# A change to a kernel

A Trainium2 kernel in raw Bass. Each change is traced through the code before it is run; then its result is given, and at the end why.

## The inputs

From the reference program:

~~~python
D_MODEL = 1024
BATCH = 1
SEQ = 512
DEPTH = 2
N_MIXERS = 2
ROPE_THETA = 10000.0
EPS = 1e-6
Q_BLOCK = 128
NEG_INF = -1e30
MAX_POS_OFFSET = 1024
DA_HEAD_DIM = 64
DA_HEADS = D_MODEL // (2 * DA_HEAD_DIM)
MLA_HEADS = 16
MLA_NOPE = 64
MLA_ROPE = 32
MLA_V = 64
MLA_Q_RANK = 384
MLA_KV_RANK = 256
N_GROUPS = 4
EXPERTS_PER_GROUP = 8
TOP_K = 2
EXPERT_FF = 256
kernel_name = "hybrid_diffattn_mla_hmoe_adaln"
~~~

The reference program's inputs, by name, type and shape:

~~~text
x: float32 [1, 512, 1024]
c: float32 [1, 1024]
positions: int32 [1, 512]
ada_w: float32 [2, 1024, 6144]
ada_b: float32 [2, 6144]
norm_mix: float32 [2, 1024]
norm_ffn: float32 [2, 1024]
da_w_qkv: float32 [1, 1024, 3072]
da_q_norm: float32 [1, 64]
da_k_norm: float32 [1, 64]
da_lambda_q1: float32 [1, 64]
da_lambda_k1: float32 [1, 64]
da_lambda_q2: float32 [1, 64]
da_lambda_k2: float32 [1, 64]
da_subln: float32 [1, 128]
da_w_o: float32 [1, 1024, 1024]
mla_w_in: float32 [1, 1024, 672]
mla_q_a_norm: float32 [1, 384]
mla_kv_a_norm: float32 [1, 256]
mla_w_uq: float32 [1, 384, 1536]
mla_w_ukv: float32 [1, 256, 2048]
mla_q_nope_norm: float32 [1, 64]
mla_q_pe_norm: float32 [1, 32]
mla_k_nope_norm: float32 [1, 64]
mla_k_pe_norm: float32 [1, 32]
mla_w_o: float32 [1, 1024, 1024]
moe_w_group: float32 [2, 1024, 4]
moe_b_group: float32 [2, 4]
moe_w_router: float32 [2, 1024, 32]
moe_b_router: float32 [2, 4, 8]
moe_w1: float32 [2, 4, 8, 1024, 256]
moe_w3: float32 [2, 4, 8, 1024, 256]
moe_w2: float32 [2, 4, 8, 256, 1024]
~~~

## The kernel

This version passes the check below. Parts that the changes do not touch are left out, as marked.

~~~python
import math
from contextlib import ExitStack
import concourse.bass as bass
from concourse import mybir
# ... lines 5 to 10 stand in the diff
P = 128
D = 1024
S = 512
T = S // P
C = D // P
EPS = 1e-6
NEG = -1e30
# ... lines 18 to 24 left out
QR, KVR = 384, 256
QRC, KVC = QR // P, KVR // P
G, EPG, E, FF = 4, 8, 32, 256
CAP = 64
PAIRS = E // 2
OVER = 2 * CAP
LEVELS = -(-(S - CAP) // OVER)
TAILS = 2 * S // CAP
NPAIR = PAIRS + TAILS
LAST = PAIRS - 1
# ... lines 35 to 44 stand in the diff
ADA_SLOTS = (4, 5, 12, 13)
FIRST_SLOTS = (4, 5, 12, 13, 14, 15, 0, 1)
NH = 512
TRI_STEP = S - P
TRI = (T - 1) * TRI_STEP + S
V_SHIFT, V_SCALE, V_GATE = 0, 1, 2
# ... lines 51 to 57 left out
        self.eng, self.sem, self.n = eng, sem, 0
    def link(self, instruction):
        self.n += 1
        instruction.then_inc(self.sem, 1)
        self.eng.wait_ge(self.sem, self.n)
# ... lines 63 to 85 left out
    before = AHEAD + sum(2 if m % 3 < 2 else 1 for m in range(n))
    return range(before, before + (2 if n % 3 < 2 else 1))
def ring_plan(A):
# ... lines 89 to 95 left out
    first = [ada_unit(u, FIRST_SLOTS[u]) for u in range(AHEAD)] + qkv_units(0)
# ... lines 97 to 103 left out
    second = [(("in", c0 // 3), w_in[:, c0:c1, :], c1 - c0, ("lat", 2 * T)) for c0, c1 in ((0, 3), (3, 6), (6, 8))]
# ... lines 105 to 109 left out
    second = [(key, src, k, n % RING, free) for n, (key, src, k, free) in enumerate(second)]
    second[6:6] = [(("ukv", k), ukv[:, k:k + 1, :], 1, 3 * RING - KVC + k, None) for k in range(KVC)]
    return first, second
def build(nc, A, out):
    stack = ExitStack()
    with stack:
        enter = stack.enter_context
        def sb(name, shape, dt=F32):
            return enter(nc.sbuf_tensor(name, shape, dt))
        sems = {}
        def sem(name):
            if name not in sems:
                sems[name] = enter(nc.semaphore("s_" + name))
            return sems[name]
# ... lines 124 to 129 left out
        X = sb("X", [P, T, D])
        AHS = sb("AHS", [P, RING * UNIT])
        RA, RH, SCR = (AHS[:, n * 4096:(n + 1) * 4096] for n in range(3))
        RV = sb("RV", [P, 4096])
        RQK = sb("RQK", [P, RING * UNIT])
        PS = sb("PS", [P, 3072])
        GM = sb("GM", [P, D])
# ... lines 137 to 143 stand in the diff
        WGR = sb("WGR", [P, C, NR])
        RT = sb("RT", [P, T, 4, ROPE])
        small = sb("small", [P, 1184])
        idx = sb("idx", [P, NPAIR], I32)
# ... lines 148 to 162 left out
        kept = sm(PACK_KEPT)
        at = [0]
# ... lines 165 to 173 left out
        NRM, ADB, bgrs = packed(2, 2, C), packed(2, 6, C), packed(2, NR)
        subc, qnc, knc, qan, kvan = packed(1), packed(1), packed(1), packed(QRC), packed(KVC)
        assert at[0] == PACK_KEPT
        MODC = sm(2, 6, C)
        GC = sm(4, C)
# ... lines 179 to 190 left out
        Wt = sm(T, 2)
        th = sm(LEVELS)
        i8 = sm(EPG)
        i32f = sm(E)
        first = sm(E)
        wslot = sm(NPAIR)
# ... lines 197 to 204 left out
        def view(region, at, *shape):
            v = region[:, at:at + math.prod(shape)]
            if len(shape) == 2:
                return v.rearrange("p (a b) -> p a b", a=shape[0])
            if len(shape) == 3:
                return v.rearrange("p (a b c) -> p a b c", a=shape[0], b=shape[1])
            if len(shape) == 4:
                return v.rearrange("p (a b c d) -> p a b c d", a=shape[0], b=shape[1], c=shape[2])
            return v
# ... lines 214 to 238 left out
        xo = view(GM, 0, D)
        xgT = [view(RV, 2048 + 1024 * b, C, P) for b in range(2)]
        ysb = [view(PS, 1024 * b, D) for b in range(2)]
# ... lines 242 to 254 stand in the diff
        def turned_pair(t):
            return SCR[:, t * P:t * P + 2 * TRI].rearrange("p (a n) -> p a n", a=2)[:, :, 0:(t + 1) * TRI_STEP].rearrange(
                "p a (k q) -> p a k q", k=t + 1)[:, :, :, 0:P]
        def turned_keys(a, k):
            return SCR[:, TRI * a + k * (TRI_STEP + P):TRI * a + k * TRI_STEP + S]
        bank = [RQK[:, :].rearrange("p (s n) -> p s n", s=RING), ring, AHS[:, :].rearrange("p (s n) -> p s n", s=RING)]
        RING_BANK = 1
# ... lines 262 to 264 left out
        PB = [PP[n // 2][:, n % 2, :] for n in range(8)]
# ... lines 266 to 268 left out
        for l in range(2):
# ... lines 270 to 278 left out
            for n in range(PAIRS):
                for k in range(6):
                    slot = (RING, 0, 2 * RING)[n % BANKS] + (k if n % BANKS != RING_BANK else (first_slot[l] + k) % RING)
# ... lines 282 to 293 left out
        def _(sp):
            def load_x(src, t):
                sp.dma_start(X[:, t, :], src[t * P:(t + 1) * P, :]).then_inc(sem(f"xl{t}"), 16)
            def stream(l):
                for n, (src, k, slot, held) in enumerate(plan[l]):
                    if l == 0 and 2 <= n < 2 + T:
                        load_x(A["x"][0], n - 2)
                    if l == 1 and n == 0:
                        sp.wait_ge(sem("xl1"), 32)
                    if l == 1 and n == 3:
                        for t in range(2, T):
                            sp.dma_start(Y[t], y_rows[0][t]).then_inc(sem(f"xl{t}"), 16)
                    if l == 1 and n == 6:
                        sp.wait_ge(sem("xc"), T)
                    if held:
                        sp.wait_ge(sem(held[0]), held[1])
                    cols = src.shape[-1]
                    dst = unit(slot)[:, 0:k * cols].rearrange("p (k n) -> p k n", k=k)
                    sp.dma_start(dst, src).then_inc(s_w[slot], 16)
            def free_scores(l, k):
                sp.wait_ge(sem("sc"), 32 * (l + 1))
            def free_ring(l, k):
                name, value = moe_holder[l][(first_slot[l] + k) % RING]
                sp.wait_ge(sem(name), value)
            def free_projected(l, k):
                if k < 2:
                    sp.wait_ge(*((sem("mla_kv"), 4 * T) if l else (sem("wo"), 2 * T)))
# ... lines 321 to 327 stand in the diff
                    w, e = (w1, w3, w2)[k // 2], n + PAIRS * (k % 2)
                    if n < BANKS:
                        (free_scores, free_ring, free_projected)[n](l, k)
                    else:
                        sp.wait_ge(sem("aby"[k // 2]), PAIRS * l + n - BANKS + 1)
                    sp.dma_start(dst(k), w[l][e]).then_inc(s_w[arrival[l][("moe", n, k)][0]], 16)
            for l in range(2):
                stream(l)
                if l:
                    sp.wait_ge(sem("sc"), 32 + 8)
                    sp.wait_ge(sem("xw"), 16 * T)
# ... lines 339 to 345 stand in the diff
                    j = 2 * i + b
                    e = sp.value_load(CTL[0:1, bass.ds(j + 1, 1)], min_val=0, max_val=E - 1)
                    for m, (w, pair_done, tile_done) in enumerate(((w1, "a", "oab"), (w3, "b", "oab"), (w2, "y", "oy"))):
                        if b or not isinstance(i, int):
                            sp.wait_ge(sem(f"{tile_done}{l}"), j)
                        else:
                            sp.wait_ge(sem(pair_done), PAIRS * l + BETWEEN - 1)
# ... lines 353 to 357 left out
                with sp.If(0 < tails):
                    sp.wait_ge(sem(f"oy{l}"), tails)
                    sp.sem_inc(sem("sp_turns"), 1)
# ... lines 361 to 363 left out
            for t in range(T):
                sp.wait_ge(sem("res"), 2 * T + t + 1)
                sp.dma_start(out[t * P:(t + 1) * P, :], X[:, t, :]).then_inc(sem("out"), 16)
            sp.wait_ge(sem("out"), 16 * T)
        @block.tensor
        def _(pe):
            mm = nc.tensor.matmul
            def take(l, *key):
                slot, value = arrival[l][key]
                pe.wait_ge(s_w[slot], value)
# ... lines 374 to 409 left out
            def keep_busy(bank, n):
                for _ in range(n):
                    mm(PB[bank][:, 0:P], ident[:, :], ident[:, :], start=True, stop=True)
# ... lines 413 to 440 left out
                wait(pe, sem("oe"), i - 1)
# ... lines 442 to 458 left out
                    wait(pe, sem("omla"), g - 1)
# ... lines 460 to 475 left out
            def project_out(l):
# ... lines 477 to 489 left out
                        pe.wait_ge(sem("omla"), 8)
# ... lines 491 to 496 left out
                def logits(t):
# ... lines 498 to 516 left out
                logits(1)
                keep_busy(3, 7)
                transpose_x(k1, 3)
# ... lines 520 to 541 stand in the diff
                last.then_inc(done, 1)
            def turn_pair(l, n):
                b, m = n % 2, PAIRS * l + n
                pe.wait_ge(sem(f"gath{b}"), 16 * (PAIRS // 2 * l + n // 2 + 1))
# ... lines 546 to 565 left out
            def expert_step(l, n):
                tiles = ((0, CAP, 0), (CAP, 2 * CAP, 1))
                b, m, w = n % 2, PAIRS * l + n, stored(l, n)
                def arrived(k):
                    for e in range(2):
                        slot, value = arrival[l][("moe", n, 2 * k + e)]
                        pe.wait_ge(s_w[slot], value)
# ... lines 573 to 575 left out
                wait(pe, sem("sil"), m)
                into_hidden(PB[2], b, w, 0, tiles).then_inc(sem("a"), 1)
# ... lines 578 to 583 stand in the diff
                wait(pe, sem("hT"), m)
                turn_hidden(sem("ht"))
# ... lines 586 to 589 left out
            def overflow_tile(l, i, b):
                j, tiles = 2 * i + b, ((0, OVER, 0),)
                w = stored(l, BETWEEN + 1)
                if not b and isinstance(i, int):
                    pe.wait_ge(sem("xA"), PAIRS * l + BETWEEN + 1)
                    pe.wait_ge(sem("xD"), PAIRS * l + BETWEEN + 1)
                    pe.wait_ge(sem("yD"), PAIRS * l + BETWEEN)
# ... lines 597 to 617 left out
            def experts(l):
                turn_pair(l, 0)
                for n in range(BETWEEN):
                    expert_step(l, n)
                pe.wait_ge(sem("ctl"), l + 1)
                tails = pe.value_load(CTL[0:1, 0:1], min_val=0, max_val=TAILS)
                def overflow(i, b):
                    overflow_tile(l, i, b)
                overflow_steps(pe, tails, overflow)
                for n in range(BETWEEN, PAIRS):
                    expert_step(l, n)
                for t in range(T if l else 0):
                    mix_last(1, t)
# ... lines 631 to 739 left out
            pe.wait_ge(sem("oe"), 32)
# ... lines 741 to 749 left out
        def _(act):
# ... lines 751 to 753 left out
            act.dma_start(kept, A["kept"]).then_inc(sem("kept"), 16)
# ... lines 755 to 771 left out
            def modulate(k, t):
# ... lines 773 to 775 left out
                for c in range(C // 2):
                    last = fn(HT[:, c, t * P:(t + 1) * P], PB[2 * t][:, c * P:(c + 1) * P], ACT.Identity,
                              bias=MODC[:, l, 3 * w + V_SHIFT, c:c + 1], scale=GC[:, k, c:c + 1])
# ... lines 779 to 845 left out
                       scale=inv[:, i % 4, 0:1]).then_inc(sem("oe"), 1)
# ... lines 847 to 859 left out
                    act.wait_ge(sem("oe"), 32)
# ... lines 861 to 904 left out
            def mla():
# ... lines 906 to 931 left out
                def output(g):
                    act.wait_ge(sem("av"), 32 + 4 * g + 4)
                    fn(OTM[:, g, :], PB[6 + g % 2][:, :], ACT.Identity).then_inc(sem("omla"), 1)
# ... lines 935 to 950 left out
                    if i:
                        attend(i - 1)
# ... lines 953 to 964 stand in the diff
                              bias=MODC[:, l, 3 + V_SHIFT, c:c + 1], scale=GC[:, 2 * l + 1, c:c + 1])
                last.then_inc(done, 1)
# ... lines 967 to 983 left out
            def overflow_tile(l, i, b):
                j = 2 * i + b
                act.wait_ge(sem(f"oturn{l}"), 2 * j + 1)
                if not b and isinstance(i, int):
                    act.wait_ge(sem("b"), PAIRS * l + BETWEEN)
# ... lines 989 to 999 left out
            def experts(l):
                modulate_pair(l, 0)
                for n in range(BETWEEN):
                    expert_step(l, n)
                    modulate_pair(l, n + 1)
                act.wait_ge(sem("ctl"), l + 1)
                tails = act.value_load(CTL[0:1, 0:1], min_val=0, max_val=TAILS)
                def overflow(i, b):
                    overflow_tile(l, i, b)
                overflow_steps(act, tails, overflow)
                fn(sd[:, 7:8], eps, ACT.Silu)
                for n in range(BETWEEN, PAIRS):
                    expert_step(l, n)
                    if n < LAST:
                        modulate_pair(l, n + 1)
                load_rows(l)
# ... lines 1016 to 1045 left out
        def _(dve):
# ... lines 1047 to 1049 left out
            tt, ts, stt, red = v.tensor_tensor, v.tensor_scalar, v.scalar_tensor_tensor, v.tensor_reduce
            def over(ap, axis, n):
                ap = ap.unsqueeze(axis)
                shape = list(ap.shape)
                shape[axis] = n
                return ap.broadcast_to(shape)
            v.memset(eps, EPS).then_inc(sem("tables"), 1)
            def ada(u):
                slot, value = arrival[0][("ada", u)]
# ... lines 1059 to 1067 left out
                        dve.wait_ge(sem("kept"), 16)
# ... lines 1069 to 1131 left out
            def da_attention():
                def weigh(i):
                    t, b = i % T, i % 2
                    L = (t + 1) * P
                    dve.wait_ge(sem("exp"), i + 1)
                    wait(dve, sem("oe"), i - 3)
                    link(v.reciprocal(inv[:, i % 4], ls[:, b]))
                    link(stt(cross[:, b:b + 1], ls[:, b, 0:1], lam[:, 3:4], inv[:, i % 4, 1:2], ALU.mult, ALU.mult))
                    stt(pr[b][:, 0, 0:L], pr[b][:, 1, 0:L], cross[:, b:b + 1], pr[b][:, 0, 0:L], ALU.mult,
                        ALU.add).then_inc(sem("p"), 1)
# ... lines 1142 to 1163 left out
            def residual(l, t):
                if l:
                    dve.wait_ge(sem(f"xl{t}"), 48)
                for n in range(2):
                    m = 8 * l + 2 * t + n
                    dve.wait_ge(sem("wo"), m + 1)
                    tmp = view(PS, 1024 + NH * n, NH)
                    cols = slice(n * NH, (n + 1) * NH)
                    tt(tmp, PB[2 * t + n][:, :], GM[:, cols], ALU.mult).then_inc(sem("oev"), 1)
# ... lines 1173 to 1191 left out
            def add_row(t, k):
                dve.wait_ge(sem(f"xl{t}"), 32)
                link(tt(X[:, t], X[:, t], Y[t][:, k], ALU.add))
            def update(t):
# ... lines 1196 to 1283 stand in the diff
                for k in range(5):
                    sh, new = 1 << k, incl[:, k % 2]
                    v.tensor_copy(new[:, 0:sh], cur[:, 0:sh])
                    link(tt(new[:, sh:], cur[:, sh:], cur[:, 0:E - sh], ALU.add))
                    cur = new
# ... lines 1289 to 1319 stand in the diff
                link(tt(o16, o16, over(i32f, 1, TAILS), ALU.mult))
                link(red(tailf[:, 1:], o16, AX.X, ALU.add))
                link(v.tensor_copy(tailf[:, 0:1], cur[:, E - 1:E]))
                v.tensor_copy(CTL[:, :], tailf[0:1, :]).then_inc(sem("ctl"), 1)
# ... lines 1324 to 1341 left out
            def expert_step(l, n):
                m = PAIRS * l + n
                dve.wait_ge(sem("b"), m + 1)
# ... lines 1345 to 1350 stand in the diff
                    dve.wait_ge(sem("iota"), 2 * l + 2)
                    spread(hot_last, tokf[:, n:n + 1])
                dve.wait_ge(sem("y"), m + 1)
                wait(dve, sem(f"scat{n % 2}"), 16 * (SCATS[n % 2] * l + n // 2))
# ... lines 1355 to 1360 stand in the diff
                dve.wait_ge(sem(f"oturn{l}"), 2 * j + 1)
                if not b and isinstance(i, int):
                    dve.wait_ge(sem("b"), PAIRS * l + BETWEEN)
# ... lines 1364 to 1372 left out
                rows_out(0, wci[:, 0:1], sem(f"oyD{l}"))
                dve.wait_ge(sem(f"oyD{l}"), j + 1)
                v.memset(wci[:, 1:2], 0.0)
# ... lines 1376 to 1382 stand in the diff
                tails = dve.value_load(CTL[0:1, 0:1], min_val=0, max_val=TAILS)
                def overflow(i, b):
                    overflow_tile(l, i, b)
                overflow_steps(dve, tails, overflow)
                for n in range(BETWEEN, PAIRS):
                    expert_step(l, n)
                if l:
                    dve.wait_ge(sem("xl0"), 64)
                    link(tt(X[:, 0], X[:, 0], Y[0][:, 0], ALU.add))
                    link(tt(X[:, 0], X[:, 0], Y[0][:, 1], ALU.add))
                    dve.wait_ge(sem("mix"), T + 1)
                    add_mixed(0, (2, 3)).then_inc(sem("xc"), 1)
                    dve.wait_ge(sem("xc"), T + 1)
                    v.memset(wci[:, 1:2], 0.0).then_inc(sem("res"), 1)
                    for t in range(1, T):
                        add_last(1, t)
                        add_sums(t).then_inc(sem("res"), 1)
            def latent_rows(t):
                o = [PB[2 * (t % 2)], PB[2 * (t % 2) + 1]]
                dve.wait_ge(sem("lsd"), t + 1)
                v.reciprocal(rs[:, 4:7], sd[:, 4:7]).then_inc(sem("lrs"), 1)
# ... lines 1404 to 1406 left out
                ts(LT_[:, QR:], o[1][:, 0:KVR], rs[:, 5:6], None, ALU.mult).then_inc(sem("ln"), 1)
# ... lines 1408 to 1512 left out
            def tables():
# ... lines 1514 to 1516 left out
                red(lam[:, 0:2], lp, AX.X, ALU.add).then_inc(sem("tables"), 1)
# ... lines 1518 to 1523 left out
                for part in (PI_A, PI_B, PI_C):
                    link(stt(ang, kk, -part, ang, ALU.mult, ALU.add))
                ts(ang, ang, math.pi * (1 - 1e-7), -math.pi * (1 - 1e-7), ALU.min, ALU.max).then_inc(sem("tables"), 1)
                dve.wait_ge(sem("sin"), 1)
# ... lines 1528 to 1533 stand in the diff
                link(tt(cs, cs, cs, ALU.mult))
                link(ts(cs, cs, -2.0, 1.0, ALU.mult, ALU.add))
# ... lines 1536 to 1570 left out
            gate(1)
            experts(1)
# ... lines 1573 to 1579 stand in the diff
            pool.wait_ge(sem("pool"), 1)
            g.affine_select(out=ident[:, :], in_=ident[:, :], compare_op=ALU.not_equal, fill=1.0, base=0,
                            pattern=[[-1, P]], channel_multiplier=1).then_inc(sem("const"), 1)
            g.affine_select(out=tri[:, :], in_=tri[:, :], compare_op=ALU.is_gt, fill=0.0, base=0,
                            pattern=[[1, P]], channel_multiplier=-1).then_inc(sem("const"), 1)
            g.affine_select(out=mneg[:, :], in_=mneg[:, :], compare_op=ALU.is_ge, fill=MASK, base=0,
# ... lines 1586 to 1591 stand in the diff
            g.iota(i16f, [[1, TAILS]], base=0, channel_multiplier=0, allow_small_or_imprecise_dtypes=True)
            g.iota(first, [[CAP, 2], [P, PAIRS]], base=0, channel_multiplier=0, allow_small_or_imprecise_dtypes=True)
            g.iota(th, [[OVER, LEVELS]], base=CAP, channel_multiplier=0, allow_small_or_imprecise_dtypes=True).then_inc(sem("pool"), 1)
            pool.wait_ge(sem("pool"), 2)
            def router_weights(l):
                pool.dma_start(WGR[:, :, :], A["router"][l]).then_inc(sem("wgr"), 16)
# ... lines 1598 to 1600 left out
            def gate_out(l, w):
                pool.wait_ge(sem("mod"), 6 * l + 3 * w + V_GATE + 1)
                pool.dma_start(mod_d[2 * l + w].rearrange("(p c) -> p c", c=C), MODC[:, l, 3 * w + V_GATE]).then_inc(sem("mo"), 16)
# ... lines 1604 to 1615 left out
            def layer(l):
                pool.wait_ge(sem("av"), 32 * (l + 1))
                g.iota(iota_p.rearrange("p (a b c d) -> p a b c d", a=2, b=2, c=8), [[64, 2], [32, 2], [1, 8], [8, 4]], base=0,
# ... lines 1619 to 1624 stand in the diff
                    pool.wait_ge(sem("pool"), 3)
                    for m in range(2):
                        pool.dma_start(y_d[m].rearrange("(a p) n -> p a n", p=P),
                                       GF[:, :].unsqueeze(1).broadcast_to([P, 2 * T, D])).then_inc(sem("mo"), 16)
# ... lines 1629 to 1638 left out
                def gather_pair(n):
                    if n < PAIRS:
                        b, q = n % 2, PAIRS // 2 * l + n // 2
                        wait(pool, sem("xgt"), PAIRS * l + n - 1 if n >= 2 else 0)
                        wait(pool, sem(f"gath{b}"), 16 * q)
                        gather(xg[b], idx[:, n:n + 1], sem(f"gath{b}"))
# ... lines 1645 to 1648 left out
                def scatter_pair(n):
                    b, q = n % 2, n // 2
                    wait(pool, sem(f"scat{1 - b}"), 16 * (SCATS[1 - b] * l + q + b))
                    pool.wait_ge(sem("yD"), PAIRS * l + n + 1)
                    scatter(b, row[:, n:n + 1], sem(f"scat{b}"))
                def overflow(i, b):
# ... lines 1655 to 1657 left out
                    else:
                        g.tensor_copy(ci[:, 0:1], idx[:, bass.ds(PAIRS + j, 1)])
                        g.tensor_copy(ci[:, 1:2], row[:, bass.ds(PAIRS + j, 1)]).then_inc(sem(f"gi{l}"), 1)
# ... lines 1661 to 1668 left out
                    settle()
                pool.wait_ge(sem("idx"), 2 * l + 1)
# ... lines 1671 to 1680 stand in the diff
                tails = pool.value_load(CTL[0:1, 0:1], min_val=0, max_val=TAILS)
                overflow_steps(pool, tails, overflow)
# ... lines 1683 to 1685 left out
                g.iota(token_row, [[1, S]], base=0, channel_multiplier=0,
                       allow_small_or_imprecise_dtypes=True).then_inc(sem("iota"), 1)
# ... lines 1688 to 1693 left out
                if l == 0:
                    router_weights(1)
                    for t in range(T):
                        pool.wait_ge(sem("xc"), t + 1)
                        pool.dma_start(x_d[t * P:(t + 1) * P, :], X[:, t, :]).then_inc(sem("xw"), 16)
# ... lines 1699 to 1703 left out
def kernel(**inputs):
# ... lines 1705 to 1716 left out
    laid = {n: np.ascontiguousarray(inputs[n]) for n in _INS}
    ada = np.asarray(inputs["ada_w"]).reshape(2, D, 6, P, C)
# ... lines 1719 to 1725 stand in the diff
         one["mla_q_a_norm"].reshape(QRC, P).T, one["mla_kv_a_norm"].reshape(KVC, P).T], axis=1), dtype=np.float32)
# ... lines 1727 to 1733 stand in the diff
        arrays["in_" + name] = a
        A[name] = nc.dram_tensor("in_" + name, a.shape, mybir.dt.from_np(a.dtype), kind="ExternalInput").ap()
# ... lines 1736 to 1739 left out
~~~

## The check

Each version is built for the chip and then run in the instruction-level simulator with its race detector on. The run must end, and the outputs must be finite and agree with the reference within bounds. A version can fail by a data race, a semaphore race, a deadlock, NaN or inf, wrong values, a read of memory that it has not written, or a refusal by the build. The simulator fills memory that was never written with NaN and refuses most reads of bytes that still belong to an earlier tile.

## Change 1, to the kernel above

~~~diff
--- before.py
+++ after.py
@@ -5,6 +5,8 @@
 F32 = mybir.dt.float32
 BF16 = mybir.dt.bfloat16
 I32 = mybir.dt.int32
+U32 = mybir.dt.uint32
+F16 = mybir.dt.float16
 ALU = mybir.AluOpType
 ACT = mybir.ActivationFunctionType
 AX = mybir.AxisListType
@@ -35,10 +37,11 @@
 BETWEEN = 9
 SCATS = (LAST + 1) // 2, LAST // 2
 NOWHERE = 1 << 20
-NR = G + E
+NR = E + 2 * G
+NCOL = NR // EPG
 UNIT = 2048
 AHEAD = 8
-PACK_KEPT = 4 * C + 12 * C + 2 * (G + E) + 3 + QRC + KVC
+PACK_KEPT = 4 * C + 12 * C + 2 * NR + 3 + QRC + KVC
 PACK_EARLY = 2 * DH + 2 * ROPE + 4 * DH + DH // 2 + ROPE // 2
 RING = 6
 BANKS = 3
@@ -137,7 +140,8 @@
         GF = sb("GF", [P, D])
         ident = sb("ident", [P, P])
         tri = sb("tri", [P, P])
-        ones = sb("ones", [P, P])
+        trib = sb("trib", [P, P], BF16)
+        onesb = sb("onesb", [P, P], BF16)
         mneg = sb("mneg", [P, P])
         identb = sb("identb", [P, P], BF16)
         maskb = sb("maskb", [P, P], BF16)
@@ -242,13 +246,35 @@
         sil = view(PS, 2048, FF)
         hid = view(PS, 2048 + FF, 2, P)
         hidT = view(PS, 2048 + 2 * FF, 2, P)
-        MS = view(SCR, 3840, T + 1, E)
-        iota_p = view(PS, 2048, P)
-        starts = view(PS, 2048 + P, NPAIR)
-        steps1 = view(PS, 2048 + P + NPAIR, NPAIR)
-        token1 = view(PS, 2048 + P + 2 * NPAIR, T, 2)
-        hotp = view(SCR, 2816, 2 * T, P)
-        hotn = view(SCR, 2304, 2, 2 * T, NPAIR)
+        at = [2816]
+        def scratch(region, *shape, dt=F32):
+            n = math.prod(shape) * (1 if dt == F32 else 2) // (1 if dt == F32 else 4)
+            v = region[:, at[0]:at[0] + n]
+            at[0] += n
+            v = v if dt == F32 else v.bitcast(dt)
+            names = "abcd"[:len(shape)]
+            return v.rearrange(f"p ({' '.join(names)}) -> p {' '.join(names)}", **dict(zip(names[:-1], shape[:-1])))
+        iota_p, starts, steps1 = scratch(PS, P), scratch(PS, NPAIR), scratch(PS, NPAIR)
+        token1, token_v = scratch(PS, T, 2), scratch(PS, T, 2)
+        assert at[0] <= 3072
+        at = [2048]
+        scores_, masked, best, best_at = scratch(PS, T, NCOL, EPG), scratch(PS, T, E), scratch(PS, T, 8), scratch(PS, T, 8)
+        Mb = scratch(PS, T, E, dt=BF16)
+        hot_step, hot_token = scratch(PS, 2 * T, PAIRS), scratch(PS, 2 * T, PAIRS, dt=F16)
+        half_of, place, over_cap, raw = scratch(PS, 2 * T), scratch(PS, 2 * T), scratch(PS, 2 * T), scratch(PS, 2 * T)
+        assert at[0] <= 2816
+        at = [0]
+        probs, top, not_group, cand4 = scratch(PS, T, NCOL, EPG), scratch(PS, T, NCOL), scratch(PS, T, G), scratch(PS, T, G)
+        top4, OH, picked = scratch(PS, T), scratch(PS, T, 2, E), scratch(PS, T, 2, E)
+        hot_place = scratch(PS, 2 * T, P, dt=F16)
+        at[0] -= 512
+        hotn = scratch(PS, 2, 2 * T, NPAIR)
+        gate_, s1, rank, spot, slotf, over_rank = (scratch(PS, T), scratch(PS, T), scratch(PS, T, E), scratch(PS, T, E),
+                                                   scratch(PS, 2 * T), scratch(PS, T, E))
+        cnt, extra, cum, incl, base = scratch(PS, E), scratch(PS, E), scratch(PS, E), scratch(PS, 2, E), scratch(PS, E)
+        step1, empty, second, tailf = scratch(PS, 2 * T), scratch(PS, NPAIR), scratch(PS, NPAIR), scratch(PS, 1 + TAILS)
+        assert at[0] <= 2048
+        hotp = view(GM, 0, 2 * T, P)
         def turned(a, t):
             return SCR[:, TRI * a + t * P:TRI * a + t * P + (t + 1) * TRI_STEP].rearrange(
                 "p (k q) -> p k q", k=t + 1)[:, :, 0:P]
@@ -321,7 +347,7 @@
                 elif k < 4:
                     sp.wait_ge(sem("lg"), T * (l + 1))
                 else:
-                    sp.wait_ge(sem("ctl"), l + 1)
+                    sp.wait_ge(*((sem("omla"), 8) if l else (sem("oe"), 32)))
             def experts(l, n, parts=range(6)):
                 dst = stored(l, n)
                 for k in parts:
@@ -339,7 +365,7 @@
                     for t in range(T):
                         load_x(x_d, t)
                 for n in range(BETWEEN):
-                    experts(l, n)
+                    experts(l, n, (4, 5, 0, 1, 2, 3) if n == BANKS - 1 else range(6))
                 sp.wait_ge(sem("ctl"), l + 1)
                 tails = sp.value_load(CTL[0:1, 0:1], min_val=0, max_val=TAILS)
                 def overflow(i, b):
@@ -520,22 +546,31 @@
                 logits(2)
                 logits(3)
             def route(l):
-                pe.wait_ge(sem("el"), 2 * l + 1)
+                pe.wait_ge(sem("el"), l + 1)
                 keep_busy(3, 16)
-                pe.wait_ge(sem("el"), 2 * l + 2)
+                pe.wait_ge(sem("M"), l + 1)
+                ranks = PB[6][:, 0:T * E].rearrange("p (t e) -> p t e", t=T)
+                mm(PB[6][:, 0:T * E], trib[:, :], Mb.rearrange("p t e -> p (t e)"), start=True, stop=False)
+                for t in range(T - 1):
+                    last = mm(ranks[:, t + 1:], onesb[:, :], Mb[:, t].unsqueeze(1).broadcast_to([P, T - 1 - t, E]),
+                              start=False, stop=t == T - 2)
+                last.then_inc(sem("rank"), 1)
+                for t in range(T):
+                    last = mm(PB[7][:, T * E:(T + 1) * E], onesb[:, :], Mb[:, t], start=t == 0, stop=t == T - 1)
+                last.then_inc(sem("rank"), 1)
+                keep_busy(3, 5)
+                for h in range(2):
+                    pe.wait_ge(sem("hotp"), 2 * l + h + 1)
+                    for j in range(T * h, T * h + T):
+                        last = mm(PB[2][:, 0:PAIRS], hot_place[:, j], hot_token[:, j], start=j == 0, stop=j == 2 * T - 1)
+                last.then_inc(sem("tab"), 1)
+                pe.wait_ge(sem("idx"), 2 * l + 1)
                 keep_busy(3, 22)
-                pe.wait_ge(sem("M"), l + 1)
-                M = SCR[:, 256:256 + T * E]
-                mm(PB[1][:, 0:T * E], tri[:, :], M, start=True, stop=False)
-                mm(PB[1][:, 0:T * E], ones[:, :], MS[:, 0:T], start=False, stop=True)
-                mm(PB[1][:, T * E:(T + 1) * E], ones[:, :], MS[:, T], start=True, stop=True).then_inc(sem("rank"), 1)
-                keep_busy(3, 36)
+            def weigh_places(l):
                 pe.wait_ge(sem("hot"), l + 1)
                 for j in range(2 * T):
-                    last = mm(PB[2][:, 0:2 * NPAIR], hotp[:, j], hotn[:, :, j], start=j == 0, stop=j == 2 * T - 1)
+                    last = mm(PB[7][:, 0:2 * NPAIR], hotp[:, j], hotn[:, :, j], start=j == 0, stop=j == 2 * T - 1)
                 last.then_inc(sem("tab"), 1)
-                pe.wait_ge(sem("idx"), 2 * l + 1)
-                keep_busy(3, 20)
             def turn_rows(rows, done):
                 for c in range(C):
                     last = nc.tensor.transpose(PB[c % 2][:, (c // 2) * P:(c // 2 + 1) * P], rows[:, c * P:(c + 1) * P], ident[:, :])
@@ -578,6 +613,8 @@
                 arrived(1)
                 wait(pe, sem("hid"), m)
                 into_hidden(PB[3], b, w, 1, tiles).then_inc(sem("b"), 1)
+                if n == 0:
+                    weigh_places(l)
                 if n < LAST:
                     turn_pair(l, n + 1)
                 pe.wait_ge(sem("hid"), m + 1)
@@ -953,12 +990,8 @@
                 attend(31)
                 output(7)
             def gate(l):
-                act.wait_ge(sem("el"), 2 * l + 1)
-                v = view(SCR, 0, T, G)
-                fn(v, v, ACT.Exp).then_inc(sem("ele"), 1)
-                act.wait_ge(sem("el"), 2 * l + 2)
-                v = view(SCR, 512, T, EPG)
-                fn(v, v, ACT.Exp).then_inc(sem("ele"), 1)
+                act.wait_ge(sem("el"), l + 1)
+                fn(scores_, scores_, ACT.Exp).then_inc(sem("ele"), 1)
             def modulate_rows(l, b, done):
                 for c in range(0, C, 2):
                     last = fn(xgT[b][:, c, :], PB[0][:, (c // 2) * P:(c // 2 + 1) * P], ACT.Identity,
@@ -1196,88 +1229,58 @@
                 add_row(t, 0)
                 add_row(t, 1)
                 add_last(0, t)
-            def first_max(oh, s, width, iota_, tmp):
-                m, cand = tmp
-                link(red(m, s, AX.X, ALU.max))
-                link(tt(oh, s, over(m, 2, width), ALU.is_ge))
-                link(stt(cand, oh, -100.0, over(iota_, 1, T), ALU.mult, ALU.add))
-                link(red(m, cand, AX.X, ALU.min))
-                link(tt(oh, cand, over(m, 2, width), ALU.is_equal))
             def gate(l):
-                at = [0]
-                def r(*shape):
-                    x = view(SCR, at[0], *shape)
-                    at[0] += math.prod(shape)
-                    assert at[0] <= 4096
-                    return x
-                gl = view(SCR, 0, T, G)
-                M = view(SCR, 256, T, E)
-                el = view(SCR, 512, T, EPG)
-                at[0] = 544
-                m4, gb, ohg, cg = r(T), r(T, G), r(T, G), r(T, G)
-                gate_, br, es, cand, oh1, oh2, tmp8 = r(T), r(T, EPG), r(T, EPG), r(T, EPG), r(T, EPG), r(T, EPG), r(T, EPG)
-                s1 = r(T)
-                LG = r(T, NR)
-                sel = r(T * EPG, G)
-                OH = r(T, 2, E)
-                tmp = r(T, 2, E)
-                rank, slot, slotf = r(T, E), r(T, E), r(2 * T)
-                cnt, extra, cum, incl, base, ge = r(E), r(E), r(E), r(2, E), r(E), r(T, E)
-                step1, empty, second = r(2 * T), r(NPAIR), r(NPAIR)
-                cmp = sel.rearrange("p e k -> p (e k)").rearrange("p (e k) -> p e k", k=LEVELS)
-                tailf = r(1 + TAILS)
-                assert at[0] <= 2304
+                bgr = bgrs[:, l].rearrange("p (g e) -> p g e", g=NCOL)
+                logits = PB[0][:, 0:T * NR].rearrange("p (t g e) -> p t g e", t=T, g=NCOL)
+                slots = picked.rearrange("p t k e -> p (t k) e")
+                dve.wait_ge(sem("kept"), 16)
+                dve.wait_ge(sem("iota"), 2 * l + 1)
                 dve.wait_ge(sem("lg"), 4 * (l + 1))
-                dve.wait_ge(sem("kept"), 16)
-                bgr = bgrs[:, l]
-                dve.wait_ge(sem("iota"), 2 * l + 1)
-                link(v.tensor_copy(LG, PB[0][:, 0:T * NR].rearrange("p (t n) -> p t n", t=T)))
-                link(red(m4, LG[:, :, 0:G], AX.X, ALU.max))
-                tt(gl, LG[:, :, 0:G], over(m4, 2, G), ALU.subtract).then_inc(sem("el"), 1)
-                dve.wait_ge(sem("ele"), 2 * l + 1)
-                link(red(m4, gl, AX.X, ALU.add))
-                link(v.reciprocal(m4, m4))
-                link(tt(gl, gl, over(m4, 2, G), ALU.mult))
-                link(tt(gb, gl, over(bgr[:, 0:G], 1, T), ALU.add))
-                first_max(ohg, gb, G, i8[:, 0:G], (m4, cg))
-                link(tt(cg, gl, ohg, ALU.mult))
-                link(red(gate_, cg, AX.X, ALU.add))
-                sel4 = sel.rearrange("p (t e) g -> p t e g", t=T)
-                link(tt(sel4, LG[:, :, G:].rearrange("p t (g e) -> p t e g", g=G), over(ohg, 2, EPG), ALU.mult))
-                link(red(el, sel4, AX.X, ALU.add))
-                link(tt(sel4, over(bgr[:, G:].rearrange("p (g e) -> p e g", g=G), 1, T), over(ohg, 2, EPG), ALU.mult))
-                link(red(br, sel4, AX.X, ALU.add))
-                link(red(m4, el, AX.X, ALU.max))
-                tt(el, el, over(m4, 2, EPG), ALU.subtract).then_inc(sem("el"), 1)
-                dve.wait_ge(sem("ele"), 2 * l + 2)
-                link(red(m4, el, AX.X, ALU.add))
-                link(v.reciprocal(m4, m4))
-                link(tt(el, el, over(m4, 2, EPG), ALU.mult))
-                link(tt(es, el, br, ALU.add))
-                first_max(oh1, es, EPG, i8, (m4, cand))
-                link(stt(es, oh1, NEG, es, ALU.mult, ALU.add))
-                first_max(oh2, es, EPG, i8, (m4, cand))
-                for k, oh in enumerate((oh1, oh2)):
-                    for g in range(G):
-                        last = tt(OH[:, :, k, g * EPG:(g + 1) * EPG], oh, over(ohg[:, :, g], 2, EPG), ALU.mult)
-                v.memset(MS[:, 0], 0.0)
+                link(red(top, logits, AX.X, ALU.max))
+                tt(scores_, logits, over(top, 3, EPG), ALU.subtract).then_inc(sem("el"), 1)
+                dve.wait_ge(sem("ele"), l + 1)
+                link(red(top, scores_, AX.X, ALU.add))
+                link(v.reciprocal(top, top))
+                link(tt(probs, scores_, over(top, 3, EPG), ALU.mult))
+                link(tt(scores_, probs, over(bgr, 1, T), ALU.add))
+                groups = scores_[:, :, G, 0:G]
+                link(red(top4, groups, AX.X, ALU.max))
+                link(tt(not_group, groups, over(top4, 2, G), ALU.is_ge))
+                link(stt(cand4, not_group, -100.0, over(i8[:, 0:G], 1, T), ALU.mult, ALU.add))
+                link(red(top4, cand4, AX.X, ALU.min))
+                link(tt(not_group, cand4, over(top4, 2, G), ALU.not_equal))
+                link(stt(masked.rearrange("p t (g e) -> p t g e", g=G), over(not_group, 3, EPG), NEG, scores_[:, :, 0:G],
+                         ALU.mult, ALU.add))
+                for t in range(T):
+                    last = v.max(best[:, t], masked[:, t])
                 link(last)
-                link(tt(M, OH[:, :, 0], OH[:, :, 1], ALU.add))
                 for t in range(T):
-                    last = tt(MS[:, t + 1], MS[:, t], M[:, t], ALU.add)
-                    if t < T - 1:
-                        link(last)
-                last.then_inc(sem("M"), 1)
-                for k, oh in enumerate((oh1, oh2)):
-                    link(tt(tmp8, el, oh, ALU.mult))
-                    link(red(Wt[:, :, k], tmp8, AX.X, ALU.add))
-                link(tt(s1, Wt[:, :, 0], Wt[:, :, 1], ALU.add))
-                link(v.reciprocal(s1, s1))
-                link(tt(s1, s1, gate_, ALU.mult))
-                link(tt(Wt, Wt, over(s1, 2, 2), ALU.mult))
-                dve.wait_ge(sem("rank"), l + 1)
-                link(v.tensor_copy(rank, PB[1][:, 0:T * E].rearrange("p (t e) -> p t e", t=T)))
-                link(v.tensor_copy(cnt, PB[1][:, T * E:(T + 1) * E]))
+                    last = v.max_index(best_at[:, t].bitcast(U32), best[:, t], masked[:, t])
+                link(last)
+                link(tt(OH, over(over(i32f, 1, 2), 1, T), over(best_at[:, :, 0:2].bitcast(U32), 3, E), ALU.is_equal))
+                tt(Mb, OH[:, :, 0], OH[:, :, 1], ALU.add).then_inc(sem("M"), 1)
+                oh = OH.rearrange("p t k e -> p (t k) e")
+                tt(hot_step, oh[:, :, 0:PAIRS], oh[:, :, PAIRS:], ALU.add)
+                link(red(half_of, oh[:, :, PAIRS:], AX.X, ALU.add))
+                tt(hot_token, hot_step, over(token_v.rearrange("p t k -> p (t k)"), 2, PAIRS), ALU.mult)
+                link(ts(half_of, half_of, float(CAP), None, ALU.mult))
+                dve.wait_ge(sem("rank"), 2 * l + 1)
+                link(tt(picked, OH, over(PB[6][:, 0:T * E].rearrange("p (t e) -> p t e", t=T), 2, 2), ALU.mult))
+                link(red(raw, slots, AX.X, ALU.add))
+                ts(over_cap, raw, CAP - 0.5, 1024.0, ALU.is_ge, ALU.mult)
+                link(tt(place, raw, half_of, ALU.add))
+                link(tt(place, place, over_cap, ALU.add))
+                for h in range(2):
+                    js = slice(T * h, T * h + T)
+                    tt(hot_place[:, js], over(place[:, js], 2, P), over(iota_p, 1, T), ALU.is_equal).then_inc(sem("hotp"), 1)
+                dve.wait_ge(sem("rank"), 2 * l + 2)
+                link(v.tensor_copy(cnt, PB[7][:, T * E:(T + 1) * E]))
+                v.tensor_copy(rank, PB[6][:, 0:T * E].rearrange("p (t e) -> p t e", t=T))
+                dve.wait_ge(sem("tab"), 2 * l + 1)
+                ts(second[:, 0:PAIRS], PB[2][:, 0:PAIRS], S + 0.5, -float(S), ALU.is_le, ALU.mult)
+                link(ts(empty[:, 0:PAIRS], PB[2][:, 0:PAIRS], -1.0, 2.0 * S, ALU.mult, ALU.add))
+                tt(idx[:, 0:PAIRS], empty[:, 0:PAIRS], second[:, 0:PAIRS], ALU.add).then_inc(sem("idx"), 1)
+                cmp = masked.rearrange("p t e -> p (t e)").rearrange("p (e k) -> p e k", k=LEVELS)
                 link(tt(cmp, over(cnt, 2, LEVELS), over(th, 1, E), ALU.is_gt))
                 link(red(extra, cmp, AX.X, ALU.add))
                 cur = extra
@@ -1289,31 +1292,46 @@
                 link(tt(cum, cur, extra, ALU.subtract))
                 link(ts(base, cum, float(OVER), float(E * CAP - CAP), ALU.mult, ALU.add))
                 link(tt(base, base, first, ALU.subtract))
-                link(ts(ge, rank, float(CAP), None, ALU.is_ge))
-                link(tt(ge, ge, over(base, 1, T), ALU.mult))
-                link(tt(slot, rank, ge, ALU.add))
-                link(tt(slot, slot, over(first, 1, T), ALU.add))
-                link(tt(tmp, OH, over(slot, 2, 2), ALU.mult))
-                link(red(slotf, tmp.rearrange("p t k e -> p (t k) e"), AX.X, ALU.add))
-                ge8 = tmp.rearrange("p t k e -> p (t k) e")
-                link(tt(ge8, over(slotf, 2, NPAIR), over(starts, 1, 2 * T), ALU.is_ge))
-                link(red(step1, ge8, AX.X, ALU.add))
+                link(ts(over_rank, rank, float(CAP), None, ALU.is_ge))
+                link(tt(over_rank, over_rank, over(base, 1, T), ALU.mult))
+                link(tt(spot, rank, over_rank, ALU.add))
+                link(tt(spot, spot, over(first, 1, T), ALU.add))
+                link(tt(picked, OH, over(spot, 2, 2), ALU.mult))
+                link(red(slotf, slots, AX.X, ALU.add))
+            def weigh(l):
+                slots = picked.rearrange("p t k e -> p (t k) e")
+                for k in range(2):
+                    tt(picked[:, :, k], probs[:, :, 0:G].rearrange("p t g e -> p t (g e)"), OH[:, :, k], ALU.mult)
+                tt(cand4, probs[:, :, G, 0:G], not_group, ALU.mult)
+                link(red(top4, probs[:, :, G, 0:G], AX.X, ALU.add))
+                link(red(Wt.rearrange("p t k -> p (t k)"), slots, AX.X, ALU.add))
+                link(red(gate_, cand4, AX.X, ALU.add))
+                link(tt(s1, Wt[:, :, 0], Wt[:, :, 1], ALU.add))
+                link(v.reciprocal(s1, s1))
+                link(tt(gate_, top4, gate_, ALU.subtract))
+                link(stt(s1, s1, 2.0, gate_, ALU.mult, ALU.mult))
+                link(tt(Wt, Wt, over(s1, 2, 2), ALU.mult))
+                link(tt(slots, over(slotf, 2, NPAIR), over(starts, 1, 2 * T), ALU.is_ge))
+                link(red(step1, slots, AX.X, ALU.add))
                 link(stt(slotf, step1, -float(P), slotf, ALU.mult, ALU.add))
                 link(ts(slotf, slotf, float(P), None, ALU.add))
                 link(tt(hotn[:, 1], over(step1, 2, NPAIR), over(steps1, 1, 2 * T), ALU.is_equal))
                 tt(hotn[:, 0], hotn[:, 1], over(token1.rearrange("p t k -> p (t k)"), 2, NPAIR), ALU.mult)
                 link(tt(hotn[:, 1], hotn[:, 1], over(Wt.rearrange("p t k -> p (t k)"), 2, NPAIR), ALU.mult))
                 tt(hotp, over(slotf, 2, P), over(iota_p, 1, 2 * T), ALU.is_equal).then_inc(sem("hot"), 1)
-                dve.wait_ge(sem("tab"), l + 1)
-                ts(second, PB[2][:, 0:NPAIR], S + 0.5, -float(S), ALU.is_ge, ALU.mult)
-                link(ts(empty, PB[2][:, 0:NPAIR], 0.0, float(NOWHERE), ALU.is_equal, ALU.mult))
-                link(stt(empty, PB[2][:, 0:NPAIR], -1.0, empty, ALU.add, ALU.add))
-                tt(idx[:, :], empty, second, ALU.add).then_inc(sem("idx"), 1)
+            def tables_out(l):
+                dve.wait_ge(sem("tab"), 2 * l + 2)
+                v.tensor_copy(wslot, PB[7][:, NPAIR:2 * NPAIR]).then_inc(sem("wslot"), 1)
+                ts(second, PB[7][:, 0:NPAIR], S + 0.5, -float(S), ALU.is_ge, ALU.mult)
+                link(ts(empty, PB[7][:, 0:NPAIR], 0.0, float(NOWHERE), ALU.is_equal, ALU.mult))
+                link(stt(empty, PB[7][:, 0:NPAIR], -1.0, empty, ALU.add, ALU.add))
+                tt(idx[:, PAIRS:], empty[:, PAIRS:], second[:, PAIRS:], ALU.add)
                 tt(tokf, empty, second, ALU.add)
                 v.tensor_copy(row[:, :], empty).then_inc(sem("idx"), 1)
-                v.tensor_copy(wslot, PB[2][:, NPAIR:2 * NPAIR]).then_inc(sem("wslot"), 1)
-                o16 = view(SCR, 2816, TAILS, E)
-                o16b = view(SCR, 2816 + TAILS * E, TAILS, E)
+            def control(l):
+                cur = incl[:, 0]
+                o16 = view(GM, 0, TAILS, E)
+                o16b = view(GM, TAILS * E, TAILS, E)
                 link(tt(o16, over(i16f, 2, E), over(cum, 1, TAILS), ALU.is_ge))
                 link(tt(o16b, over(i16f, 2, E), over(cur, 1, TAILS), ALU.is_lt))
                 link(tt(o16, o16, o16b, ALU.mult))
@@ -1345,6 +1363,9 @@
                 dve.wait_ge(sem("sil"), m + 1)
                 wait(dve, sem("ht"), m)
                 hidden(sem("hid"))
+                if n == 0:
+                    tables_out(l)
+                    dve.wait_ge(sem("wslot"), l + 1)
                 if n < LAST:
                     modulate_pair(l, n + 1)
                 else:
@@ -1355,6 +1376,8 @@
                 if n == BETWEEN + 1:
                     dve.wait_ge(sem("rows"), l + 1)
                 rows_out(n % 2, wslot[:, n:n + 1], sem("yD"))
+                if n == 0:
+                    control(l)
             def overflow_tile(l, i, b):
                 j = 2 * i + b
                 v.tensor_copy(wci[:, 0:1], wslot[:, bass.ds(PAIRS + j, 1)])
@@ -1376,7 +1399,7 @@
             def experts(l):
                 dve.wait_ge(sem(f"gf{l}"), 16)
                 modulate_pair(l, 0)
-                dve.wait_ge(sem("wslot"), l + 1)
+                weigh(l)
                 for n in range(BETWEEN):
                     expert_step(l, n)
                 dve.wait_ge(sem("ctl"), l + 1)
@@ -1528,6 +1551,7 @@
                 link(tt(lam[:, 2:3], lam[:, 1:2], lam[:, 0:1], ALU.subtract))
                 link(ts(lam[:, 3:4], lam[:, 2:3], -LAMBDA_INIT, None, ALU.add))
                 ts(qnc, qnc, QK ** -0.5, None, ALU.mult)
+                ts(bgrs[:, :, E:], bgrs[:, :, E:], 0.5, None, ALU.mult)
                 link(ts(subc, subc, 1.0 - LAMBDA_INIT, None, ALU.mult))
                 dve.wait_ge(sem("sin"), 2)
                 sn, cs = view(SCR, 2048, T, 48), view(SCR, 2304, T, 48)
@@ -1573,7 +1597,7 @@
         @block.gpsimd
         def _(pool):
             g = nc.gpsimd
-            g.memset(ones[:, :], 1.0)
+            g.memset(onesb[:, :], 1.0)
             g.memset(ident[:, :], 0.0)
             g.memset(mneg[:, :], 0.0)
             g.memset(tri[:, :], 1.0).then_inc(sem("pool"), 1)
@@ -1586,6 +1610,7 @@
                             pattern=[[-1, P]], channel_multiplier=1).then_inc(sem("const"), 1)
             pool.wait_ge(sem("const"), 3)
             g.tensor_copy(identb[:, :], ident[:, :]).then_inc(sem("const"), 1)
+            g.tensor_copy(trib[:, :], tri[:, :])
             g.tensor_copy(maskb[:, :], mneg[:, :]).then_inc(sem("const"), 1)
             g.iota(i8, [[1, EPG]], base=0, channel_multiplier=0, allow_small_or_imprecise_dtypes=True)
             g.iota(i32f, [[1, E]], base=0, channel_multiplier=0, allow_small_or_imprecise_dtypes=True)
@@ -1619,6 +1644,7 @@
                        channel_multiplier=0, allow_small_or_imprecise_dtypes=True)
                 g.iota(starts, [[P, NPAIR]], base=0, channel_multiplier=0, allow_small_or_imprecise_dtypes=True)
                 g.iota(steps1, [[1, NPAIR]], base=1, channel_multiplier=0, allow_small_or_imprecise_dtypes=True)
+                g.iota(token_v, [[-P, T], [-S, 2]], base=2 * S, channel_multiplier=-1, allow_small_or_imprecise_dtypes=True)
                 g.iota(token1, [[P, T], [S, 2]], base=1, channel_multiplier=1,
                        allow_small_or_imprecise_dtypes=True).then_inc(sem("iota"), 1)
                 if l == 0:
@@ -1671,10 +1697,12 @@
                 pool.wait_ge(sem("xd"), 16 * T * (l + 1))
                 for n in range(2):
                     gather_pair(n)
-                pool.wait_ge(sem("idx"), 2 * l + 2)
                 for n in range(BETWEEN):
                     gather_pair(n + 2)
+                    if n == 0:
+                        pool.wait_ge(sem("idx"), 2 * l + 2)
                     if n == 2:
+                        pool.wait_ge(sem("ctl"), l + 1)
                         gather(xo, idx[:, PAIRS:PAIRS + 1], sem(f"og{l}"))
                     scatter_pair(n)
                 pool.wait_ge(sem("ctl"), l + 1)
@@ -1719,7 +1747,7 @@
     laid["ada_t"] = np.ascontiguousarray(ada.transpose(0, 2, 3, 4, 1)).reshape(12, P, C, D)
     laid["positions"] = np.ascontiguousarray(np.asarray(inputs["positions"])[0].reshape(T, P).T)
     freqs = [(10000.0 ** (-np.arange(0, dim, 2, dtype=np.float64) / dim)).astype(np.float32) for dim in (DH, ROPE)]
-    bias = [np.concatenate([np.ravel(inputs["moe_b_group"][l]), np.ravel(inputs["moe_b_router"][l])]) for l in range(2)]
+    bias = [np.concatenate([np.ravel(inputs["moe_b_router"][l])] + 2 * [np.ravel(inputs["moe_b_group"][l])]) for l in range(2)]
     laid["kept"] = np.ascontiguousarray(np.concatenate(
         [cols(inputs["norm_mix"], (2,)), cols(inputs["norm_ffn"], (2,)), cols(inputs["ada_b"], (2, 6)), *rows(*bias),
          one["da_subln"][:, None], padded(one["mla_q_nope_norm"]), padded(one["mla_k_nope_norm"]),
@@ -1727,7 +1755,7 @@
     laid["early"] = np.ascontiguousarray(np.concatenate(
         rows(one["da_q_norm"], one["da_k_norm"], one["mla_q_pe_norm"], one["mla_k_pe_norm"], one["da_lambda_q1"],
              one["da_lambda_k1"], one["da_lambda_q2"], one["da_lambda_k2"], *freqs), axis=1), dtype=np.float32)
-    router = np.concatenate([np.asarray(inputs["moe_w_group"]), np.asarray(inputs["moe_w_router"])], axis=2)
+    router = np.concatenate([np.asarray(inputs["moe_w_router"])] + 2 * [np.asarray(inputs["moe_w_group"])], axis=2)
     laid["router"] = np.ascontiguousarray(router.reshape(2, P, C, NR))
     arrays, A = {}, {}
     for name, a in laid.items():
~~~

### Trace

1. The hunks, in order.
   - Types U32 and F16. NR goes 36 to 40, NCOL = 5, PACK_KEPT follows NR. `ones` becomes bf16 `trib` and `onesb`.
   - Gate scratch moves from SCR to PS, hotp moves to GM, and hotn overlays `hot_place`.
   - SP frees SCR slots on `oe` or `omla`. Bank 2 loads parts 4 and 5 first.
   - PE `route`: ranks in PB[6], counts in PB[7], an early table in PB[2]. `weigh_places` in PB[7] follows step 0's `b`.
   - ACT `gate`: one Exp. DVE `gate` is rewritten and split into `weigh`, `tables_out` and `control`.
   - `bgrs[:, :, E:]` is halved. Pool adds onesb, trib and token_v, and its `idx` and `ctl` waits move. Host bias and router are reordered.

2. Scratch sizes in fp32 words.
   - From 2816: 128+32+32+8+8 = 208, ending at 3024.
   - From 2048: 160+128+32+32+64+128+64+32 = 640, ending at 2688.
   - From 0: probs 160, top 20, not_group 16, cand4 16 and top4 4 put OH at 216 and picked at 472. hot_place is 728..1240. `at[0] -= 512` makes hotn (2·8·32 = 512) fill exactly that range. gate_ through over_rank take 400 (1640). cnt, extra, cum, incl and base take 192 (1832). The last four take 89, ending at 1921.
   - All three asserts hold. `small` grows by 8 words inside 1184; its total cannot be formed because lines are left out.

3. Does the softmax on five columns compute the old gate? Column 4 holds the four group logits twice, so each probability is half the true one. `ts(bgrs[:, :, E:], ..., 0.5, ...)` halves the group bias, so the argmax is unchanged. In `weigh`, top4 is 0.5 and gate_ first sums the unchosen halves. Their difference is half the chosen probability, and `stt(s1, s1, 2.0, gate_, ...)` restores it. Expert columns normalise over their own eight.

4. Top two. Unchosen groups get NEG, so `v.max` returns the chosen group's eight in order. `max_index` runs after `link(last)`, and slots 0:2 feed OH against i32f. `Iota` for i32f precedes the `iota` wait at 2l+1. Operands have at most three free dims, and each two-input instruction has at most one PSUM tensor.

5. Ranks. `trib` is copied after `pool.wait_ge(sem("const"), 3)`, and the maskb copy that follows on the same engine carries the increment. tri is 1 where column > partition, an exclusive prefix within a tile.
   - t=0 adds to ranks 1..3, t=1 to 2..3, t=2 to 3, which also has stop.
   - Only the first matmul starts bank 6, so its bits survive. The Trainium skill's PSUM page says a matmul without `first_mm` adds where the bit is set, and the first matmul wrote all 128 columns.
   - Counts start separately in bank 7. bf16 ones are exact.

6. Bank timing. DVE reads PB[6] after rank 2l+1 while PE writes PB[7], a different bank. `cnt` is read after 2l+2. PE touches PB[7] again only after `hot`, which DVE raises later. PB[6] and PB[7] served residual t=3; M is later on DVE than that read.

7. Early table. half_of·64 + raw gives 0..63 for experts below 16 and 64..127 above. A rank ≥ 64 adds 1024, so no iota_p matches. token_v is 1024−p−128t−512k, from 1024 down to 1, exact in fp16. For k=0 x ≥ 513; for k=1 x ≤ 512, so `is_le` S+0.5 subtracts 512: idx is the token in both cases.
   - An empty slot has x=0, giving 1024−512 = 512. Is that read as a row? It is one past the 512 rows, where the old value was near NOWHERE. `gather`'s limit is left out; a limit of the source's last row rejects both alike.

8. Semaphores, l=0.
   - hotp 1, 2; tab 1; idx 1 from DVE; PE passes its idx wait and turns pair 0.
   - DVE finishes `gate`, does modulate_pair(0), then `weigh` raises hot 1.
   - PE raises b=1 before `weigh_places`, which needs only hot. tab 2 releases `tables_out`, raising wslot and idx 2. DVE raised hid before waiting on tab, so PE is not held up.
   - l=1 has el 2, ele 2, rank 3 and 4, hotp 3 and 4, tab 3 and 4, idx 3 and 4. These counts match the waits. No cycle is seen.

9. Does the early idx release let an expert overwrite live scratch? `cmp` lies in masked, 2208..2336, over sil (2048..2304) and hid. The gather can start at idx 1, but sil needs PE's product of xgT, and DVE's part of xgT comes from `modulate_pair(l, 0)` after `gate`. The exact PE wait for n=0 is left out, though the overflow code shows `xA` and `xD` being awaited. `weigh` itself may run beside ACT's sil, but touches only words below 2048, from 2816, GM and small.

10. ysb[0] is words 0..1023, written by rows_out(0) after `tables_out`, when hotn has been read by PE (tab). `control` then reads incl (1736), cum (1704) and writes tailf (1904), all in ysb[1], which rows_out(1) writes later on DVE. The scan's last k=4 leaves its result in `incl[:, 0]`, as `control` takes it.

11. GM. hotp fills 0..1023 after residual's last read on the same engine. `control` puts o16 there after tab 2l+2. Pool's gather into xo, also GM, now waits `ctl` l+1 at n==2, behind the last read of o16. Pool reads tail idx and row only after idx 2l+2 at n==0. Early gathers read columns 0..15 while DVE writes 16..31: disjoint.

12. Pool at n=0: gather_pair(2) needs xgt 1, raised by turn_pair(0), and gath0 16, raised by gather 0. The ctl wait at n=2 needs only DVE step 0. DVE step 0 needs gathers 0 and 1 at most, so no deadlock.

13. SCR release. k≥4 of bank 2 lands in AHS slots 4 and 5, which is SCR. Gate no longer uses it, nor MS, hotn or hotp. With oe 32 every attention output has been evacuated, hence the turned probabilities were consumed; omla 8 says the same for MLA. Parts have separate slots with separate s_w, so the order 4,5,0,1,2,3 keeps each slot's count. Any other late SCR reader would be in left-out lines.

14. PB[7] in `weigh_places`. y(0) could run while DVE reads PB[7] in `tables_out`, since hid is raised first. Should y(0) use bank 7 this would be a collision by the PSUM page. The y banks are left out; banks 0 and 1 hold turned rows, 2 and 3 the hidden products, and no printed line puts y(0) in 7. The question stays open but has no printed failure.

15. iotas at 2816..3024 are written after av 32(l+1). They avoid residual's tmp (1024..2047) and hidT, which ends at 2816. Other PS views are not shown.

16. Weighing: no printed line gives a fault. The riskiest printed access is `control` using GM, closed by `pool.wait_ge(sem("ctl"), l + 1)`. Residual doubt is the y bank against PB[7], the gather limit and hidden uses of PS and SCR. The forecast is a pass.

Verdict before the run: it passes the check (chance of passing: 75 in 100).

### Result

The version passed the check. It also gave the right result on a Trainium2 chip.

## Why change 1 passed

A near version failed with a data race:

~~~text
PsumBankConflict: PSUM bank conflict (core 0): DVE READ(PP3) and the earlier PE WRITE(PP3) both use PSUM bank 6, partitions 0-31, and nothing orders them: the earlier instruction is PE instruction #782 and engine DVE is only synchronized with PE instructions through #778.
Prior Instruction I-1985 :  PE Matmult out=[dt.float32@PP3_set+128:[[1024, 128], [1, 32]]] in=[dt.bfloat16@PS_set+4896:[[6144, 128], [1, 32]], dt.bfloat16@onesb_set:[[128, 128], [1, 128]]] start_tensor_calc=False stop_tensor_calc=True tile_size=(128, 128) tile_position=(0, 0)  update:S[s_rank]++1
[cut]
~~~

From that version to this one:

~~~diff
--- before.py
+++ after.py
@@ -557,5 +557,5 @@
                 last.then_inc(sem("rank"), 1)
                 for t in range(T):
-                    last = mm(PB[6][:, T * E:(T + 1) * E], onesb[:, :], Mb[:, t], start=t == 0, stop=t == T - 1)
+                    last = mm(PB[7][:, T * E:(T + 1) * E], onesb[:, :], Mb[:, t], start=t == 0, stop=t == T - 1)
                 last.then_inc(sem("rank"), 1)
                 keep_busy(3, 5)
@@ -1275,5 +1275,5 @@
                     tt(hot_place[:, js], over(place[:, js], 2, P), over(iota_p, 1, T), ALU.is_equal).then_inc(sem("hotp"), 1)
                 dve.wait_ge(sem("rank"), 2 * l + 2)
-                link(v.tensor_copy(cnt, PB[6][:, T * E:(T + 1) * E]))
+                link(v.tensor_copy(cnt, PB[7][:, T * E:(T + 1) * E]))
                 v.tensor_copy(rank, PB[6][:, 0:T * E].rearrange("p (t e) -> p t e", t=T))
                 dve.wait_ge(sem("tab"), 2 * l + 1)
~~~

The easiest place to break is `route`. PE signals `rank` at 2l+1 after the rank sums in `PB[6]`, then goes straight on to the count matmuls. At that moment DVE is released to run `link(tt(picked, OH, over(PB[6]...` . What keeps this right is `mm(PB[7][:, T * E:(T + 1) * E], onesb...`, with `cnt` read from `PB[7]` only after `rank` 2l+2.

The near version put the counts in `PB[6]`, columns 128 to 159. Its message fits. The prior write is at `PP3_set+128`, and its input offset 4896 is `Mb` at t = 3 (4800 + 96), so #782 is the last of four count matmuls. DVE is ordered only through #778, the last rank matmul. The message is cut before the DVE instruction; likely it is the `picked` multiply.

The deciding rule is the Trainium skill's PSUM page, and the message applies it: two engines may not access one bank and quadrant at once, even at disjoint columns. The page says such a collision raises an error and can spoil data. The near version on a chip is not run.

The trace in hindsight. The forecast was right. Step 6 decided it: "DVE reads PB[6] after rank 2l+1 while PE writes PB[7], a different bank", exactly the pair of the near version.

Step 1 is false in "its `idx` and `ctl` waits move": only the `idx` wait moves; a `ctl` wait is added at `n == 2`, and the one after the loop stays. Step 11 reads it correctly.

Steps 7 (gather limit), 9 (PE wait for n=0), 12 (who raises `xgt`), 13 (late SCR readers), 14 (bank of y(0)) and 15 (other PS views) rested on left-out lines. The simulator pass settles these for the checked run, and the chip gave the right result. Step 16 ranked the GM reuse as riskiest and did not name the bank pair.

To carry over. When a matmul group is split so that another engine starts on the first part's semaphore, check that the matmuls issued after that signal, where nothing orders them against the read, write a different PSUM bank (or quadrant) from the one being read; disjoint columns do not help.
